# A change to a kernel

A Trainium2 kernel in raw Bass. Each change is traced through the code before it is run; then its result is given, and at the end why.

## The inputs

From the reference program:

~~~python
D_MODEL = 1024
BATCH = 1
SEQ = 1024
DEPTH = 1
N_MIXERS = 2
EPS = 1e-6
ATT_Q_HEADS = 16
ATT_KV_HEADS = 4
ATT_GROUP = ATT_Q_HEADS // ATT_KV_HEADS
ATT_HEAD_DIM = 64
WINDOW = 128
ATT_BLOCK = 128
REL_BUCKETS = 32
REL_MAX_DIST = 128
RET_HEADS = 4
RET_QK_DIM = D_MODEL // RET_HEADS
RET_V_DIM = 2 * RET_QK_DIM
RET_CHUNK = 128
ROPE_BASE = 10000.0
FFN_HIDDEN = -(-8 * D_MODEL // (3 * 256)) * 256
CHUNK = 64
N_MOD = 6
M_HEADS = 4
M_QK_DIM = 128
M_V_DIM = 256
M_QK_WIDTH = M_HEADS * M_QK_DIM
M_V_WIDTH = M_HEADS * M_V_DIM
CONV_WIDTH = 4
A_HEADS = 8
Q_LORA = 384
KV_LORA = 256
QK_NOPE = 128
QK_ROPE = 64
V_HEAD = 128
A_V_WIDTH = A_HEADS * V_HEAD
ROPE_THETA = 10000.0
Q_BLOCK = 128
N_BRANCHES = 2
IN_SIZES = (M_QK_WIDTH, M_QK_WIDTH, M_V_WIDTH, M_V_WIDTH, M_HEADS, M_HEADS,
            Q_LORA, KV_LORA, QK_ROPE, N_BRANCHES * D_MODEL)
D_IN = sum(IN_SIZES)
IN_SPLIT_POINTS = tuple(sum(IN_SIZES[:i + 1]) for i in range(len(IN_SIZES) - 1))
N_GROUPS = 4
def setup_inputs(seed=0):
    out = dict(first_inputs(seed))
    for name, value in second_inputs(seed + 1).items():
        if name != "x":
            out[name + "_2"] = value
    return out
def setup_inputs(seed=0):
    import zlib
    import numpy as np
    out = dict(_drawn_inputs(seed))
    spreads = {}
    factors = {'att_sink': 64.0,
     'mix_norm_pre': 3.931,
     'mix_norm_post': 2.864,
     'ffn_norm_pre': 2.675,
     'ffn_norm_post': 3.423,
     'mod_b_2': 3.458,
     'norm1_g_2': 8.0,
     'conv_b_2': 8.0,
     'igate_b_2': 64.0,
     'fgate_b_2': 7.545,
     'q_norm_g_2': 8.0,
     'kv_norm_g_2': 8.0,
     'w_uq_2': 3.751,
     'norm2_g_2': 5.39,
     'b_group_2': 7.762,
     'b_router_2': 8.0,
     'final_norm_g_2': 7.517}
    for name, (base, spread) in spreads.items():
        noise = np.random.default_rng([zlib.crc32(name.encode()), seed]).standard_normal(out[name].shape)
        drawn = base * np.exp(spread * noise) if base else spread * noise
        out[name] = __import__('jax').numpy.asarray(drawn.astype(out[name].dtype))
    for name, factor in factors.items():
        out[name] = (out[name] * factor).astype(out[name].dtype)
    return out
~~~

## The kernel

This version passes the check below. Parts that the changes do not touch are left out, as marked.

~~~python
from contextlib import ExitStack
import numpy as np
import concourse.bass as bass
from concourse import mybir
F32 = mybir.dt.float32
F32R = mybir.dt.float32r
I32 = mybir.dt.int32
U32 = mybir.dt.uint32
ACT = mybir.ActivationFunctionType
ALU = mybir.AluOpType
AX = mybir.AxisListType
P = 128
D = 1024
KD = D // P
S = 1024
NB = S // P
HALF = 512
# ... lines 18 to 20 left out
KIB = 1024
BASE = 16512
X_AT = BASE
A_AT = X_AT + 32 * KIB
B_AT = A_AT + 64 * KIB
W_AT = B_AT + 64 * KIB
C_AT = W_AT + 24 * KIB
FREE_AT = C_AT + 4 * KIB
# ... lines 29 to 33 left out
        self.psum = ctx.enter_context(nc.psum_tensor("psum", [P, 8, HALF], F32))
        at = C_AT
# ... lines 36 to 43 left out
    def place(self, name, shape, dt, at):
        return self.nc.alloc_sbuf_tensor_at(name, shape, dt, offset=at)
# ... lines 46 to 54 left out
        at = W_AT if raw_at else W_AT + 8 * kw
# ... lines 56 to 61 left out
    def __init__(self, chip, name, w_dram, cond_at, mod_at, places, cols=384, slots=1):
        self.chip, self.w_dram, self.cond_at, self.mod_at, self.COLS, self.slots = chip, w_dram, cond_at, mod_at, cols, slots
# ... lines 64 to 70 left out
        self.summed, self.turned = (chip.sem(f"{name}_{x}") for x in ("summed", "turned"))
# ... lines 72 to 126 left out
        at = self.mod_at
# ... lines 128 to 140 left out
def norm_modulate(chip, name, xs, n_k, n, load_x=None, update=None, gain=None, scale_col=None, shift_col=None,
# ... lines 142 to 171 left out
    with nc.Block() as block:
# ... lines 173 to 202 left out
        def _(act):
# ... lines 204 to 218 left out
            for k in range(n_k):
                if k % 2 == 0:
                    act.wait_ge(q["t"], k + 1)
                    free_ring(act, k)
                    if scale_col is not None:
                        nc.scalar.activation(full(k), tt[k % 4][:], ACT.Identity, scale=coef[:, k:k + 1],
                                             bias=chip.mod[:, shift_col + k:shift_col + k + 1]).then_inc(q["full_a"], 1)
                    else:
                        nc.scalar.activation(full(k), tt[k % 4][:], ACT.Identity, scale=coef[:, k:k + 1]).then_inc(q["full_a"], 1)
                if whole is None:
                    full_made(act, k)
                    nc.scalar.copy(hi[:, k, :], full(k)).then_inc(q["hi"], 1)
# ... lines 231 to 282 left out
def gemm(chip, name, w_dram, n_m, n_k, hi, lo, n, banks_read, on_act=None, on_dve=None, on_pool=None,
# ... lines 284 to 308 left out
    with nc.Block() as block:
# ... lines 310 to 327 left out
        def _(act):
            def split(slot, s, arrived):
                act.wait_ge(w_in[slot], arrived)
                act.wait_ge(used, s + 1)
                nc.scalar.copy(w_hi[:, slot, :], w_raw[:, slot, :]).then_inc(hi_made, 1)
# ... lines 333 to 415 left out
def project(chip, name, w_dram, n_k, hi, lo, n, y, acc, post_gain, gate_col, chunks=1, raw_at=None, load_x=None, beside=None, halves=None):
# ... lines 417 to 443 left out
    def on_act(act, j, u, sums, used, done):
# ... lines 445 to 447 left out
        if gate_col is None:
            nc.scalar.copy(tile_of(y, 2 * j + u), sums).then_inc(copied, 1)
# ... lines 450 to 511 left out
AH, AG, DH = 16, 4, 64
HPG = AH // AG
BAND = 3 * P
BIG = -8.0e30
def token_major(chip, pe, a_hi, a_lo, w_hi, w_lo, n_k, width, before, summed, bank=0):
# ... lines 517 to 525 left out
class BandWeights:
# ... lines 527 to 538 left out
    def split_hi(self, act, g, m):
        act.wait_ge(self.w_in[m % 2], (32 * g + 16 + 8 * m) if m != 1 else (16 * g + 16))
        self.nc.scalar.copy(self.hi[:, m, :], self.raw[:, m % 2, :]).then_inc(self.hi_made, 1)
# ... lines 542 to 545 left out
def opening(chip, A, h_hi, h_lo, v, bias, bias_table_dram, weights):
# ... lines 547 to 549 left out
    SH, SC = 0, KD
# ... lines 551 to 566 left out
    turned = chip.place("bias_turned", [P, AH, BAND], F32, B_AT + 32 * KIB)
# ... lines 568 to 576 left out
    with nc.Block() as block:
        @block.sync
        def _(sp):
# ... lines 580 to 602 left out
            src = bass.AP(tensor=bias_table_dram.tensor, offset=0, ap=[[1, P], [HALF, AH], [1, BAND]])
            sp.dma_start(turned[:], src).then_inc(q["spread"], 16)
            weights.load(sp, 0, 2)
        @block.gpsimd
        def _(pool):
            nc.gpsimd.memset(chip.ones[:], 1.0).then_inc(q["made"], 1)
            nc.gpsimd.memset(chip.eps[:], EPS).then_inc(q["made"], 1)
            nc.gpsimd.memset(chip.ident[:], 0.0).then_inc(q["zeroed"], 1)
            pool.wait_ge(q["zeroed"], 1)
# ... lines 612 to 660 left out
        def _(act):
# ... lines 662 to 670 left out
            nc.scalar.activation(rstd[:], chip.psum[:, 0:2, :].rearrange("p h t -> p (h t)"), ACT.Sqrt, scale=1.0 / D,
                                 bias=chip.eps[:, 0:1]).then_inc(q["root"], 1)
            act.wait_ge(q["sc_rows"], 1)
            nc.scalar.copy(sc_row[:], chip.psum[0:1, 2:4, :].rearrange("p h t -> p (h t)")).then_inc(q["sc_row"], 1)
            act.wait_ge(q["wv_in"], 16)
            nc.scalar.copy(v_hi[:], v_raw[:]).then_inc(q["v_hi"], 1)
            act.wait_ge(q["coef"], 1)
            for k in range(KD):
                if k % 2 == 0:
# ... lines 680 to 682 left out
                    nc.scalar.activation(full[k % 2][:], x[:, k, :], ACT.Identity, scale=coef[:, k:k + 1],
                                         bias=chip.mod[:, SH + k:SH + k + 1]).then_inc(q["full_a"], 1)
                full_made(act, k)
                nc.scalar.copy(h_hi[:, k, :], full[k % 2][:]).then_inc(q["hi"], 1)
# ... lines 687 to 692 left out
        def _(dve):
# ... lines 694 to 734 left out
                        dve.wait_ge(q["lo"], k - 1)
                        dve.wait_ge(q["hi"], k - 1)
                    v_.tensor_scalar(full[k % 2][:], x[:, k, :], coef[:, k:k + 1], chip.mod[:, SH + k:SH + k + 1],
                                     ALU.mult, ALU.add).then_inc(q["full_d"], 1)
                if k >= 1:
                    dve.wait_ge(q["hi"], k)
                    v_.tensor_tensor(h_lo[:, k - 1, :], full[(k - 1) % 2][:], h_hi[:, k - 1, :].bitcast(F32), ALU.subtract)\
                        .then_inc(q["lo"], 1)
            dve.wait_ge(q["spread"], 16)
            v_.tensor_copy(bias[:], turned[:, :, ::-1]).then_inc(q["bias"], 1)
# ... lines 745 to 753 stand in the diff
    pr = chip.place("ba_probs", [P, HPG, BAND + 1], F32, X_AT + 24 * KIB)
    stats = chip.place("ba_stats", [P, 4, 8], F32, FREE_AT + 12 * KIB + 256)
# ... lines 756 to 767 stand in the diff
        body(AG - 1, False)
    def band(n):
        lo, hi = max(0, n - 1), min(NB, n + 2)
        return lo, hi - lo, (lo - (n - 1)) * P
    with nc.Block() as block:
        @block.sync
        def _(sp):
            sp.dma_start(sinks[:], sink_dram.broadcast_to([P, AH])).then_inc(sink_in, 16)
            with sp.Fori(1, AG) as g:
                for m in range(3):
                    weights.load(sp, g, m)
        @block.gpsimd
        def _(pool):
            def body(g, more):
                pool.wait_ge(logits, NU * g + 2)
                nc.gpsimd.tensor_copy(bias_g[:], bias[:, ds(HPG * g, HPG), :]).then_inc(staged, 1)
                pool.wait_ge(probs, NU * g + 1)
                pool.wait_ge(pv_done, NU * g + 1)
                nc.gpsimd.tensor_copy(vg[:], v[:, :, ds(DH * g, DH)]).then_inc(staged, 1)
                nc.gpsimd.tensor_copy(lg[:, :, 0], sinks[:, ds(HPG * g, HPG)]).then_inc(staged, 1)
                if more:
                    for m in range(3):
                        weights.split_lo(pool, g + 1, m)
            pool.wait_ge(sink_in, 16)
            groups(pool, body)
        @block.scalar
        def _(act):
            act.sem_inc(pt_made, 2)
            act.sem_inc(y_written, 2)
            act.sem_inc(probs, 1)
            def split_hi(g, m):
# ... lines 799 to 821 stand in the diff
            groups(act, body)
        @block.vector
# ... lines 824 to 843 stand in the diff
                        dve.wait_ge(scored, NU * g + u + 1)
                        nc.vector.memset(nm, 0.0).then_inc(cleared, 1)
                        nc.vector.tensor_tensor_reduce(out=lg[:, i, 1:1 + nk * P], in0=chip.psum[:, 4 + u % 2, 0:nk * P],
                                                       in1=bias_g[:, i, j0:j0 + nk * P], scale=DH ** -0.5,
                                                       scalar=lg[:, i, 0:1], op0=ALU.add, op1=ALU.max,
                                                       accum_out=mx).then_inc(logits, 1)
# ... lines 850 to 857 stand in the diff
                        if i == 0:
                            dve.wait_ge(o_turned, NB * g + n + 1)
                        dve.wait_ge(rden_made, NU * g + w + 1)
                        nc.vector.tensor_scalar(o_tm[:, n % 2, i * DH:(i + 1) * DH], chip.psum[:, w % 2, 0:DH],
                                                stats[:, RD, w % 8:w % 8 + 1], None, ALU.mult).then_inc(scaled, 1)
            groups(dve, body)
        @block.tensor
        def _(pe):
            def project_tile(g, m):
                pe.wait_ge(lo_made, 3 * g + m + 2)
                for k in range(KD):
                    for p3, (w, a) in enumerate(((w_hi, h_hi), (w_hi, h_lo), (w_lo, h_hi))):
                        for h in range(2):
                            mm = nc.tensor.matmul(chip.psum[:, BANKS[m] + h, :], w[:, m, k * P:(k + 1) * P],
                                                  a[:, k, h * HALF:(h + 1) * HALF],
# ... lines 873 to 896 stand in the diff
                        for c in range(nk):
# ... lines 898 to 905 stand in the diff
                        for c in range(nk):
# ... lines 907 to 915 stand in the diff
                            mm = nc.tensor.transpose(chip.psum[:, 2 + n % 2, c * P:(c + 1) * P],
                                                     o_tm[:, n % 2, c * P:(c + 1) * P], chip.ident[:])
# ... lines 918 to 924 stand in the diff
    def __init__(self, chip, name, y, hi, lo, n_k, slot=0):
        self.nc, self.y, self.hi, self.lo, self.n_k, self.slot = chip.nc, y, hi, lo, n_k, slot
        self.hi_made, self.lo_made = chip.sem(name + "_hi_made"), chip.sem(name + "_lo_made")
    def on_act(self, act):
        for k in range(self.n_k):
            self.nc.scalar.copy(self.hi[:, k, :], self.y[:, k, :]).then_inc(self.hi_made, 1)
    def on_dve(self, dve):
        for k in range(self.n_k):
            dve.wait_ge(self.hi_made, k + 1)
            self.nc.vector.tensor_tensor(self.lo[:, k, :], self.y[:, k, :], self.hi[:, k, :].bitcast(F32),
# ... lines 935 to 941 left out
def latents(chip, w_dram, h_hi, h_lo, lat):
    nc = chip.nc
    copied = chip.sem("lat_copied")
    def on_act(act, j, u, sums, used, done):
        act.wait_ge(used, done)
        nc.scalar.copy(tile_of(lat, 2 * j + u), sums).then_inc(copied, 1)
    gemm(chip, "lat", w_dram, N_LAT, KD, h_hi, h_lo, S, lambda pe, j, u: pe.wait_ge(copied, 2 * j + u + 1),
         on_act=on_act, start={"act": lambda act: act.sem_inc(copied, 2)})
def rotary_key(chip, rope_dram, fold_dram, lat1, table, key):
    nc = chip.nc
    fold = chip.place("rk_fold", [P, P], F32, W_AT + 8 * KIB)
    turned = chip.place("rk_turned", [P, S], F32, W_AT + 12 * KIB)
# ... lines 954 to 957 left out
    def on_dve(dve):
        dve.wait_ge(loaded, 32)
        nc.vector.tensor_tensor(turned[:], lat1, table[:], ALU.mult).then_inc(made, 1)
        dve.wait_ge(folded, 1)
        nc.vector.tensor_copy(key[:], chip.psum[:, 4:6, :].rearrange("p h t -> p (h t)"))
    def on_pe(pe):
        pe.wait_ge(made, 1)
        for h in range(2):
            mm = nc.tensor.matmul(chip.psum[:, 4 + h, :], fold[:], turned[:, h * HALF:(h + 1) * HALF], start=True, stop=True)
        mm.then_inc(folded, 1)
    return on_sp, on_pe, on_dve
def latent_attention(chip, w_dram, cq, ckv, table, key, y):
# ... lines 970 to 978 left out
    pr = chip.place("la_pr", [P, 2, S], F32, FREE_AT)
    pt = chip.place("la_pt", [P, 2, S], F32, FREE_AT + 8 * KIB)
    o_tm = chip.place("la_o", [P, 2, P], F32, FREE_AT + 16 * KIB)
    stats = chip.place("la_stats", [P, 5, 4], F32, FREE_AT + 17 * KIB)
    names = ("w_in", "hi_made", "lo_made", "projected", "ready", "v_summed", "v_ready", "scored", "masked", "maxed", "negmax",
             "probs", "turned", "pt_a", "pt_b", "pv_done", "rden_made", "scaled", "o_turned", "y_written")
    (w_in, hi_made, lo_made, projected, ready, v_summed, v_ready, scored, masked, maxed, negmax, probs, turned, pt_a, pt_b,
     pv_done, rden_made, scaled, o_turned, y_written) = (chip.sem("la_" + s) for s in names)
    MX, NM, RS, RD = range(4)
# ... lines 988 to 994 left out
    with nc.Block() as block:
# ... lines 996 to 1007 left out
        def _(act):
            act.sem_inc(pt_a, 2)
            act.sem_inc(y_written, 2)
            def split_hi(h):
                act.wait_ge(w_in, 16 * h + 16)
                nc.scalar.copy(w_hi[:], raw[:]).then_inc(hi_made, 1)
            def body(h, more):
                act.wait_ge(projected, 3 * h + 1)
                nc.scalar.copy(q[:], two(0)).then_inc(ready, 1)
                act.wait_ge(projected, 3 * h + 3)
                nc.scalar.copy(k[:], two(0)).then_inc(ready, 1)
                for n in range(NB):
                    act.wait_ge(v_summed, NB * h + n + 1)
                    nc.scalar.copy(v[:, n, :], chip.psum[:, 6 + n % 2, 0:P]).then_inc(v_ready, 1)
                for u in range(NB + 4):
                    if more and u == 3:
                        split_hi(h + 1)
                    if u < NB:
                        w = (u + 1) * P
                        act.wait_ge(negmax, NB * h + u + 1)
                        nc.scalar.activation(pr[:, u % 2, 0:w], two(2 * (u % 2))[:, 0:w], ACT.Exp, scale=MLA_SCALE,
                                             bias=stats[:, NM, u % 4:u % 4 + 1],
                                             accum_out=stats[:, RS, u % 4:u % 4 + 1]).then_inc(probs, 1)
                    t = u - 1
                    if 0 <= t < NB:
                        w = min(HALF, (t + 1) * P)
                        act.wait_ge(turned, NB * h + t + 1)
                        nc.scalar.copy(pt[:, t % 2, 0:w], chip.psum[:, 4, 0:w]).then_inc(pt_a, 1)
# ... lines 1036 to 1040 left out
            act.sem_inc(probs, 1)
# ... lines 1042 to 1044 left out
        def _(dve):
            dve.sem_inc(scaled, 2)
            dve.sem_inc(pt_b, 1)
            with dve.Fori(0, MH) as h:
                dve.wait_ge(projected, 3 * h + 2)
                nc.vector.tensor_tensor(qr[:], two(2), table[:], ALU.mult).then_inc(ready, 1)
                for u in range(NB + 3):
                    b = u - 3
                    if b >= 0:
                        dve.wait_ge(pv_done, NB * h + b + 1)
                        nc.vector.reciprocal(stats[:, RD, b % 4:b % 4 + 1], stats[:, RS, b % 4:b % 4 + 1]).then_inc(rden_made, 1)
                        dve.wait_ge(o_turned, NB * h + b + 1)
                        dve.wait_ge(rden_made, NB * h + b + 1)
                        nc.vector.tensor_scalar(o_tm[:, b % 2, :], chip.psum[:, 6, (b % 2) * P:(b % 2 + 1) * P],
                                                stats[:, RD, b % 4:b % 4 + 1], None, ALU.mult).then_inc(scaled, 1)
                    if u < NB:
# ... lines 1061 to 1063 left out
                        dve.wait_ge(scored, NB * h + u + 1)
# ... lines 1065 to 1068 left out
                        nc.vector.tensor_scalar(st[NM], st[MX], -MLA_SCALE, None, ALU.mult).then_inc(negmax, 1)
                    t = u - 1
                    if DEEP <= t < NB:
                        w = (t + 1) * P - HALF
                        dve.wait_ge(turned, NB * h + t + 1)
                        nc.vector.tensor_copy(pt[:, t % 2, HALF:HALF + w], chip.psum[:, 5, 0:w]).then_inc(pt_b, 1)
        @block.tensor
        def _(pe):
            pe.sem_inc(o_turned, 2)
            with pe.Fori(0, MH) as h:
                pe.wait_ge(lo_made, h + 2)
                pe.wait_ge(probs, NB * h + 1)
                for m, (w0, n_k, (a_hi, a_lo)) in enumerate(((WQ, Q_K, cq), (WR, Q_K, cq), (WK, KV_K, ckv))):
# ... lines 1082 to 1089 left out
                    mm.then_inc(projected, 1)
                pe.wait_ge(scaled, NB * h + 2)
# ... lines 1092 to 1095 left out
                for u in range(NB + 4):
                    if u < NB:
                        if u >= 2:
                            pe.wait_ge(probs, NB * h + u)
# ... lines 1100 to 1104 left out
                        mm.then_inc(scored, 1)
                    t = u - 1
                    if 0 <= t < NB:
                        pe.wait_ge(probs, NB * h + t + 2)
# ... lines 1109 to 1114 left out
                        mm.then_inc(turned, 1)
                    b = u - 2
                    if 0 <= b < NB:
# ... lines 1118 to 1122 left out
                        pe.wait_ge(scaled, NB * h + b + 2)
# ... lines 1124 to 1128 left out
                    if b >= 0:
                        pe.wait_ge(scaled, NB * h + b + 3)
# ... lines 1131 to 1134 left out
class GateRows:
    ONE, LI, F, T, B, G, M = range(7)
    def __init__(self, chip, gates, bias_dram, rows_dram, g_cols):
        self.chip, self.gates, self.bias_dram, self.rows_dram, self.g_cols = chip, gates, bias_dram, rows_dram, g_cols
        self.r = chip.place("gr_rows", [XH, 7, S], F32, X_AT + 4 * KIB)
        self.bias = chip.place("gr_bias", [XH, 2], F32, FREE_AT + 16 * KIB)
# ... lines 1141 to 1143 left out
    def start_sp(self, sp):
        sp.dma_start(self.bias[:], self.bias_dram).then_inc(self.loaded, 16)
    def start_dve(self, dve):
        dve.memset(self.r[:, self.ONE, :], 1.0).then_inc(self.step, 1)
    def on_act(self, act, j, u):
        nc, r, step = self.chip.nc, self.r, self.step
        LI, F, T, G, M = self.LI, self.F, self.T, self.G, self.M
        if (j, u) == (1, 1):
            act.wait_ge(self.loaded, 16)
            nc.scalar.activation(r[:, LI, :], self.gates[0:XH, :], ACT.Identity, bias=self.bias[:, 0:1]).then_inc(step, 1)
            nc.scalar.activation(r[:, F, :], self.gates[32:32 + XH, :], ACT.Identity, bias=self.bias[:, 1:2]).then_inc(step, 1)
# ... lines 1155 to 1157 left out
            nc.scalar.activation(r[:, T, :], r[:, T, :], ACT.Exp, scale=-1.0).then_inc(step, 1)
# ... lines 1159 to 1161 left out
        elif (j, u) == (6, 1):
            act.wait_ge(step, 13)
            nc.scalar.activation(r[:, T, :], r[:, T, :], ACT.Exp, scale=-1.0).then_inc(step, 1)
# ... lines 1165 to 1197 left out
def mlstm(chip, w_dram, wv_dram, conv_dram, rows_dram, g_cols, h_hi, h_lo, y):
# ... lines 1199 to 1228 left out
    UNITS = [(c, j) for c in range(2) for j in range(4 * c + 4)]
    NU = len(UNITS)
# ... lines 1231 to 1241 left out
    with nc.Block() as block:
# ... lines 1243 to 1256 left out
        def _(pool):
# ... lines 1258 to 1273 left out
            def body(h, more):
                pool.wait_ge(s_["y_made"], 4 * h + 1)
                nc.gpsimd.tensor_copy(g_h[:], tile_of(g_cols, h)).then_inc(s_["staged"], 1)
                for i in range(2):
                    nc.gpsimd.tensor_copy(conv[:, i, :], tile_of(conv_all, XH * i + h)).then_inc(s_["staged"], 1)
# ... lines 1279 to 1293 left out
        def _(act):
            def split_tile(h, m, first=False):
                act.wait_ge(w_in[m % 2], 32 * h + 16 + 16 * (m // 2))
                if not first:
                    act.wait_ge(s_["projected"], NT * h + m - 1)
                nc.scalar.copy(w_hi[:, m % 2, :], raw[:, m % 2, :]).then_inc(s_["hi_made"], 1)
            def split_v(h):
                act.wait_ge(s_["vw_in"], 16 * h + 16)
                nc.scalar.copy(v_hi[:], v_raw[:]).then_inc(s_["v_hi_made"], 1)
            def body(h, more):
                for i in range(2):
                    act.wait_ge(s_["projected"], NT * h + i + 1)
                    act.wait_ge(s_["padded"], 2 * h + 2)
                    nc.scalar.copy(pre[:, i, TAPS:TAPS + S], two(2 * i)).then_inc(s_["pre_made"], 1)
                split_tile(h, 2)
                split_tile(h, 3)
                for n in range(NB):
# ... lines 1311 to 1314 left out
                    nc.scalar.copy(v[:, n, :], chip.psum[:, 4 + n % 2, 0:VW]).then_inc(s_["v_ready"], 1)
                for i in range(2):
                    act.wait_ge(s_["projected"], NT * h + 3 + i)
# ... lines 1318 to 1320 left out
                for u, (c, j) in enumerate(UNITS):
# ... lines 1322 to 1326 left out
                    if u >= 2:
                        act.wait_ge(s_["weighted"], NU * h + u)
                    own = P if DIAG[u] else 0
                    at = c * HALF + t0
                    if own:
                        nc.scalar.activation(ew[:, u % 2, 0:P], m_cut[:, at:at + P], ACT.Exp, scale=-1.0,
                                             bias=g_h[:, j:j + 1]).then_inc(s_["decay"], 1)
                    if w > own:
                        nc.scalar.activation(ew[:, u % 2, own:w], m_row[:, at + own:at + w], ACT.Exp, scale=-1.0,
                                             bias=g_h[:, j:j + 1]).then_inc(s_["decay"], 1)
# ... lines 1337 to 1341 left out
        def _(dve):
            def sums_of(i, c):
                return chip.psum[:, 2 + 3 * c + i, :]
            def floor_den(h, c):
                dve.wait_ge(s_["applied"], NU * h + (4, NU)[c])
# ... lines 1347 to 1372 left out
            with dve.Fori(0, XH) as h:
                dve.wait_ge(s_["staged"], 3 * h + 3)
# ... lines 1375 to 1386 left out
                for u, (c, j) in enumerate(UNITS):
                    t0, w = span(c, j)
                    dve.wait_ge(s_["scored"], NU * h + u + 1)
                    dve.wait_ge(s_["decay"], EXPS[-1] * h + EXPS[u])
                    if u >= 2:
                        dve.wait_ge(s_["applied"], NU * h + u - 1)
# ... lines 1393 to 1399 left out
        def _(pe):
            with pe.Fori(0, XH) as h:
                def project_tile(m):
                    pe.wait_ge(s_["lo_made"], NT * h + m + 2)
                    for k in range(KD):
                        for p3, (w, a) in enumerate(((w_hi, h_hi), (w_hi, h_lo), (w_lo, h_hi))):
                            for s in range(2):
                                mm = nc.tensor.matmul(chip.psum[:, 2 * (m % 2) + s, :], w[:, m % 2, k * P:(k + 1) * P],
                                                      a[:, k, s * HALF:(s + 1) * HALF],
                                                      start=(k == 0 and p3 == 0), stop=(k == KD - 1 and p3 == 2))
                    mm.then_inc(s_["projected"], 1)
                pe.wait_ge(s_["weighted"], NU * h + 1)
# ... lines 1412 to 1423 left out
                for u in range(NU + 1):
                    if u < NU:
                        c, j = UNITS[u]
                        t0, w = span(c, j)
                        if u >= 2:
                            pe.wait_ge(s_["weighted"], NU * h + u)
                        nc.tensor.matmul(chip.psum[:, u % 2, 0:w], qk[:, 1, j * P:(j + 1) * P],
                                         qk[:, 0, c * HALF + t0:c * HALF + t0 + w], start=True, stop=True).then_inc(s_["scored"], 1)
                    if u >= 1:
# ... lines 1433 to 1435 left out
                        pe.wait_ge(s_["weighted"], NU * h + x + 2)
# ... lines 1437 to 1441 left out
def merge(chip, name, w_dram, h, branch, out, part_dram, last, halves, beside=None):
# ... lines 1443 to 1502 left out
def gated_output(chip, w_dram, hi, lo, gate_col, load_x, halves, sums_dram):
# ... lines 1504 to 1508 left out
    halved, added, squared, summed, zero_made, zeroed = \
        (chip.sem("go_" + x) for x in ("halved", "added", "squared", "summed", "zero_made", "zeroed"))
# ... lines 1511 to 1552 left out
NE = G * EPG
# ... lines 1554 to 1557 left out
def norm_route(chip, gain, scale_col, shift_col, wr_dram, br_dram, h, h_tm_dram, x_tm, slot_w, more_rows, token_ids,
# ... lines 1559 to 1566 left out
    at = W_AT + 3 * KIB
# ... lines 1568 to 1583 left out
    at = FREE_AT + 16 * KIB
# ... lines 1585 to 1606 left out
    with nc.Block() as block:
# ... lines 1608 to 1647 left out
        def _(pe):
            def turn(t):
                if t >= 2:
                    pe.wait_ge(q["copied"], t - 1)
                src, i = (x, t) if t < NB else (h, t - NB)
# ... lines 1653 to 1700 left out
        def _(act):
            def copy(t):
                act.wait_ge(q["turned"], t + 1)
                i = t - NB
                if i >= 2:
                    act.wait_ge(t_stored[i % 2], 16 * (i // 2))
                nc.scalar.copy(x_tm[:, t, :] if t < NB else tm[:, i % 2, :], two(4 + 2 * (t % 2))).then_inc(q["copied"], 1)
            def whole(n):
                for k in range(KD):
                    act.wait_ge(q["t"], KD * n + k + 1)
                    nc.scalar.activation(half(h[:, k, :], n), tt[k % 4][:], ACT.Identity, scale=coef[:, k:k + 1],
                                         bias=chip.mod[:, shift_col + k:shift_col + k + 1]).then_inc(q["whole"], 1)
# ... lines 1713 to 1736 left out
        def _(dve):
# ... lines 1738 to 1758 left out
            dve.wait_ge(q["logits"], 1)
# ... lines 1760 to 1788 left out
            v.tensor_tensor(o32[:, 3, :, :], csum[:].rearrange("p e t -> p t e"), m, ALU.subtract).then_inc(q["before"], 1)
# ... lines 1790 to 1842 left out
def expert_order():
    order, own, more = [0, 1, 2], 3, NE
# ... lines 1845 to 1852 left out
class ExpertWeights:
# ... lines 1854 to 1869 left out
    def wait_in(self, engine, i, own, more):
        e = self.order[i]
        if e >= NE:
            engine.wait_ge(more, 16 * (e - NE + 1))
# ... lines 1874 to 1887 left out
def experts(chip, raw, xg, h_tm_dram, sums_dram, more_rows, token_ids, slot_w, weights, in_blk, of_blk, combine):
# ... lines 1889 to 1891 left out
    LAST = N_BLK - 1
# ... lines 1893 to 1924 left out
    with nc.Block() as block:
# ... lines 1926 to 2024 left out
        def _(act):
            def split_g(i, n):
# ... lines 2027 to 2030 left out
                nc.scalar.copy(cols(g_hi, n), cols(raw.g_raw[i % 3], n)).then_inc(q["g_hi_made"], 1)
            def split_d(i, n):
# ... lines 2033 to 2036 left out
                nc.scalar.copy(cols(d_hi, n), cols(raw.d_raw[i % 3], n)).then_inc(q["d_hi_made"], 1)
            def split_x(i):
# ... lines 2039 to 2041 left out
                nc.scalar.copy(flat(x_hi, i), psum_x).then_inc(q["x_hi_made"], 1)
            def split_a(i):
# ... lines 2044 to 2046 left out
                nc.scalar.copy(a_hi[:, i % 2, :], psum_a(i)).then_inc(q["a_hi_made"], 1)
# ... lines 2048 to 2052 left out
            def copy_out(i):
# ... lines 2054 to 2056 left out
                nc.scalar.copy(o[:, i % 2, :], psum_o).then_inc(q["o_made"], 1)
# ... lines 2058 to 2060 left out
            for i in range(N_BLK):
                more = i < LAST
# ... lines 2063 to 2080 left out
        def _(dve):
# ... lines 2082 to 2112 left out
            for i in range(N_BLK):
                more = i < LAST
# ... lines 2115 to 2129 left out
class Combine:
    def __init__(self, chip, x_tm, gate_r, sums_dram, final_dram, out_dram):
        self.chip, self.x_tm, self.gate_r, self.sums_dram, self.final_dram, self.out_dram = \
# ... lines 2133 to 2155 left out
    def on_act(self, act):
        nc, st = self.chip.nc, self.st
        nc.scalar.activation(self.warm[:], self.chip.ones[:, 0:1], ACT.Sqrt)
        for i in range(NB):
# ... lines 2160 to 2162 left out
            nc.scalar.activation(self.sq[:], self.mixed[:, i % 2, :], ACT.Square, accum_out=st[:, 0, i:i + 1]).then_inc(self.summed, 1)
# ... lines 2164 to 2192 left out
def two_blocks(nc, A):
    with ExitStack() as ctx:
        chip = Chip(nc, ctx)
# ... lines 2196 to 2206 left out
        bias = chip.place("bias", [P, AH, BAND], F32, X_AT)
# ... lines 2208 to 2268 left out
def layouts(I):
    def feature_tiles(w, chunks=1):
        n_k, n_m = w.shape[0] // P // chunks, w.shape[1] // P
        return w.reshape(chunks, n_k, P, n_m, P).transpose(3, 0, 2, 1, 4).reshape(n_m * chunks, P, n_k * P)
    def row_tiles(w):
        return w.reshape(-1, P, w.shape[1]).transpose(1, 0, 2).reshape(P, -1)
    def columns(v):
        return v.reshape(-1, P).T
    def modulation_steps(w, width):
        return w.reshape(KD, P, -1, width).transpose(2, 1, 0, 3).reshape(-1, P, KD * width)
    def swapped(w):
        return np.concatenate([w[:, w.shape[1] // 2:], w[:, :w.shape[1] // 2]], 1)
    def zeros(*shape):
        return np.zeros(shape, np.float32)
    rel = 255 - np.arange(HALF)
    far = np.abs(rel)
    near = 8
    log_bucket = near + (np.log(np.maximum(far, 1).astype(np.float32) / np.float32(near))
                         / np.float32(np.log(128 / near)) * np.float32(near)).astype(np.int32)
    bucket = np.where(rel > 0, 16, 0) + np.where(far < near, far, np.minimum(log_bucket, 15))
    onehot = (np.arange(32)[:, None] == bucket[None]).astype(np.float32)
    outside = np.tile(np.where(far <= 128, 0.0, BIG).astype(np.float32)[None], (AH, 1))
    w_qkv = I["att_w_qkv"][0]
    q_width, kv_width = AH * DH, AG * DH
    w_q = feature_tiles(w_qkv[:, :q_width]).reshape(AG, 2, P, D)
    w_k = w_qkv[:, q_width:q_width + kv_width].reshape(D, AG, 1, DH).repeat(2, 2).reshape(D, AG * P)
    w_k = feature_tiles(w_k).reshape(AG, 1, P, D)
    fi = I["ffn_w_in"][0]
    ffn_in = np.stack([fi[:, :FFN].reshape(D, KF, P), fi[:, FFN:].reshape(D, KF, P)], 2).reshape(D, 2 * FFN)
    w = I["w_in_2"][0]
    w_mq, w_mk, w_mv, w_mo, w_gi, w_gf, w_cq, w_ckv, w_kr, w_gm, w_ga = np.split(
        w, np.cumsum([XH * P, XH * P, D, D, XH, XH, Q_K * P, KV_K * P, 64, D]), axis=1)
    w_lat = np.concatenate([w_gi, zeros(D, 32 - XH), w_gf, zeros(D, P - 32 - XH), w_kr, swapped(w_kr), w_cq, w_ckv], 1)
    uq = I["w_uq_2"][0].reshape(Q_K * P, MH, P + 64)
    ukv = I["w_ukv_2"][0].reshape(KV_K * P, MH, 2 * P)
    w_la = np.stack([np.concatenate([row_tiles(uq[:, i, :P]),
                                     row_tiles(np.concatenate([uq[:, i, P:], swapped(uq[:, i, P:])], 1)),
                                     row_tiles(ukv[:, i, :P]), row_tiles(ukv[:, i, P:])], 1) for i in range(MH)])
    inv_freq = (1.0 / (np.float32(10000.0) ** (np.arange(0, 64, 2, dtype=np.float32) / np.float32(64)))).astype(np.float32)
    angle = np.arange(S, dtype=np.float32)[:, None] * inv_freq[None]
    cos, sin = np.cos(angle).T, np.sin(angle).T
    def merge_tiles(w_gate, w_branch):
        return np.stack([feature_tiles(w_gate), feature_tiles(w_branch)], 1).reshape(2 * KD, P, D)
    t_q, t_k, t_o = feature_tiles(w_mq), feature_tiles(w_mk), feature_tiles(w_mo)
    w_ml = np.stack([np.stack([t_q[i], t_k[i], t_o[2 * i], t_o[2 * i + 1]]) for i in range(XH)]).reshape(4 * XH, P, D)
    def expert_rows(w):
        return w.reshape(NE, -1, P, w.shape[2]).transpose(0, 2, 1, 3).reshape(NE, P, -1)
    gains = [columns(I[k][0]) for k in ("mix_norm_pre", "mix_norm_post", "ffn_norm_pre", "ffn_norm_post",
                                        "norm1_g_2", "norm2_g_2", "q_norm_g_2", "kv_norm_g_2")]
    return {
        "xT": I["x"][0].T,
        "gains": np.concatenate(gains + [zeros(P, KD - Q_K - KV_K + KD)], 1),
        "mod_w": modulation_steps(I["ada_w"][0][:, :2 * D], D),
        "mod_w1": modulation_steps(I["ada_w"][0][:, 2 * D:], 512), "mod_w2": modulation_steps(I["mod_w_2"][0], 384),
# ... lines 2323 to 2329 stand in the diff
        "w_lat": feature_tiles(w_lat), "w_la": w_la,
        "rope": np.concatenate([cos, cos, -sin, sin]).astype(np.float32),
        "fold": np.tile(np.eye(64, dtype=np.float32), (2, 2)),
        "w_merge_a": merge_tiles(w_ga, I["w_branch_a_2"][0]), "w_merge_m": merge_tiles(w_gm, I["w_branch_m_2"][0]),
        "gate_bias": np.stack([I["igate_b_2"][0], I["fgate_b_2"][0]], 1),
        "w_ml": w_ml, "w_mlv": np.stack([row_tiles(w_mv[:, i * XV * P:(i + 1) * XV * P]) for i in range(XH)]),
        "conv": np.concatenate([I["conv_w_2"][0], I["conv_b_2"]], 0).reshape(TAPS + 1, 2 * XH, P).transpose(2, 1, 0),
        "w_out": feature_tiles(I["w_out_2"][0]),
        "w_route": row_tiles(np.concatenate([I["w_group_2"][0], I["w_router_2"][0]], 1)),
        "b_route": np.concatenate([I["b_group_2"], I["b_router_2"]], 1).T,
        "w_experts_gu": expert_rows(np.concatenate([I["w_expert_gate_2"][0], I["w_expert_up_2"][0]], 2)).reshape(NE * P, -1),
        "w_experts_d": expert_rows(I["w_expert_down_2"][0]).reshape(NE * P, -1),
        "final_gain": I["final_norm_g_2"].reshape(1, D),
    }
def kernel(**inputs):
# ... lines 2345 to 2348 left out
    for name, a in layouts({k: np.asarray(v) for k, v in inputs.items()}).items():
        a = np.ascontiguousarray(a)
# ... lines 2351 to 2355 left out
    return r.results[0]["out_0_dram"].reshape(1, S, D)
~~~

## The check

Each version is built for the chip and then run in the instruction-level simulator with its race detector on. The run must end, and the outputs must be finite and agree with the reference within bounds. A version can fail by a data race, a semaphore race, a deadlock, NaN or inf, wrong values, a read of memory that it has not written, or a refusal by the build. The simulator fills memory that was never written with NaN and refuses most reads of bytes that still belong to an earlier tile.

## Change 1, to the kernel above

~~~diff
--- before.py
+++ after.py
@@ -745,9 +745,10 @@
 def band_attention(chip, weights, sink_dram, h_hi, h_lo, bias, v, y):
     nc = chip.nc
     NU = NB * HPG
+    NP = NU // 2
     w_hi, w_lo, hi_made, lo_made = weights.hi, weights.lo, weights.hi_made, weights.lo_made
     q = chip.place("ba_q", [P, 2, S], F32, B_AT)
-    kz = chip.place("ba_k", [P, 2, S], F32, B_AT + 8 * KIB)
+    kd = chip.place("ba_k", [P, S], F32, B_AT + 8 * KIB)
     sinks = chip.place("ba_sinks", [P, AH], F32, FREE_AT)
     bias_g = chip.place("ba_bias", [P, HPG, BAND], F32, FREE_AT + 128)
     lg = chip.place("ba_logits", [P, HPG, BAND + 1], F32, FREE_AT + 6 * KIB + 128)
@@ -756,12 +757,12 @@
     pt = chip.place("ba_pt", [P, 2, BAND], F32, FREE_AT + 12 * KIB + 512)
     vg = chip.place("ba_v", [P, NB, DH], F32, FREE_AT + 17 * KIB + 512)
     o_tm = chip.place("ba_o", [P, 2, HPG * DH], F32, FREE_AT + 15 * KIB + 512)
-    (sink_in, zeroed, cleared, projected, qk_ready, staged, scored, logits, negmax, probs, turned, pt_made,
+    (sink_in, cleared, projected, qk_ready, staged, scored, logits, negmax, probs, turned, pt_made,
      pv_done, rden_made, scaled, o_turned, y_written) = (chip.sem("ba_" + s) for s in (
-         "sink_in", "zeroed", "cleared", "projected", "qk_ready", "staged", "scored", "logits", "negmax",
+         "sink_in", "cleared", "projected", "qk_ready", "staged", "scored", "logits", "negmax",
          "probs", "turned", "pt_made", "pv_done", "rden_made", "scaled", "o_turned", "y_written"))
     MX, NM, RS, RD = range(4)
-    BANKS = (4, 2, 0)
+    BANKS = (4, 0, 2)
     def groups(engine, body):
         with engine.Fori(0, AG - 1) as g:
             body(g, True)
@@ -799,23 +800,23 @@
                 act.wait_ge(projected, 3 * g + m - 2)
                 weights.split_hi(act, g, m)
             def body(g, more):
-                for u in range(NU + 10):
-                    if more and u in (6, 10, 14):
-                        split_hi(g + 1, (6, 10, 14).index(u))
-                    if u < NU:
-                        n, i = divmod(u, HPG)
-                        w = 1 + band(n)[1] * P
-                        act.wait_ge(negmax, NU * g + u + 1)
-                        nc.scalar.activation(pr[:, i, 0:w], lg[:, i, 0:w], ACT.Exp, bias=stats[:, NM, u % 8:u % 8 + 1],
-                                             accum_out=stats[:, RS, u % 8:u % 8 + 1]).then_inc(probs, 1)
-                    t = u - 2
-                    if 0 <= t < NU:
-                        w = band(t // HPG)[1] * P
-                        act.wait_ge(turned, NU * g + t + 1)
-                        nc.scalar.copy(pt[:, t % 2, 0:w], chip.psum[:, 6 + t % 2, 0:w]).then_inc(pt_made, 1)
-                    b = u - 9
-                    if b >= 0 and b % HPG == 0 and b // HPG < NB:
-                        n = b // HPG
+                for p in range(NP + 3):
+                    if more and p in (3, 5, 7):
+                        split_hi(g + 1, (3, 5, 7).index(p))
+                    for u in (2 * p, 2 * p + 1):
+                        if u < NU:
+                            n, i = divmod(u, HPG)
+                            w = 1 + band(n)[1] * P
+                            act.wait_ge(negmax, NU * g + u + 1)
+                            nc.scalar.activation(pr[:, i, 0:w], lg[:, i, 0:w], ACT.Exp, bias=stats[:, NM, u % 8:u % 8 + 1],
+                                                 accum_out=stats[:, RS, u % 8:u % 8 + 1]).then_inc(probs, 1)
+                    for t in (2 * p - 2, 2 * p - 1):
+                        if 0 <= t < NU:
+                            w = band(t // HPG)[1] * P
+                            act.wait_ge(turned, NU * g + t + 1)
+                            nc.scalar.copy(pt[:, t % 2, 0:w], chip.psum[:, 6 + t % 2, 0:w]).then_inc(pt_made, 1)
+                    n = p // 2 - 2
+                    if n >= 0 and p % 2 == 0:
                         act.wait_ge(o_turned, NB * g + n + 3)
                         nc.scalar.copy(y[:, ds(2 * g, 2), n * P:(n + 1) * P],
                                        chip.psum[:, 2 + n % 2, 0:2 * P].rearrange("p (c t) -> p c t", c=2)).then_inc(y_written, 1)
@@ -824,20 +825,16 @@
         def _(dve):
             dve.sem_inc(logits, 2)
             dve.sem_inc(scaled, 2)
-            nc.vector.memset(kz[DH:P, 0, :], 0.0).then_inc(zeroed, 1)
-            nc.vector.memset(kz[0:DH, 1, :], 0.0).then_inc(zeroed, 1)
             def body(g, more):
                 for m in range(3):
                     dve.wait_ge(projected, 3 * g + m + 1)
                     src = chip.psum[:, BANKS[m]:BANKS[m] + 2, :].rearrange("p h t -> p (h t)")
-                    if m < 2:
-                        nc.vector.tensor_copy(q[:, m, :], src).then_inc(qk_ready, 1)
-                    else:
-                        nc.vector.tensor_copy(kz[0:DH, 0, :], src[0:DH, :]).then_inc(qk_ready, 1)
-                        nc.vector.tensor_copy(kz[DH:P, 1, :], src[DH:P, :]).then_inc(qk_ready, 1)
+                    nc.vector.tensor_copy((q[:, 0, :], kd[:], q[:, 1, :])[m], src).then_inc(qk_ready, 1)
                 dve.wait_ge(staged, 3 * g + 3)
-                for u in range(NU + 4):
-                    if u < NU:
+                for p in range(NP + 2):
+                    for u in (2 * p, 2 * p + 1):
+                        if u >= NU:
+                            continue
                         n, i = divmod(u, HPG)
                         _, nk, j0 = band(n)
                         mx, nm = stats[:, MX, u % 8:u % 8 + 1], stats[:, NM, u % 8:u % 8 + 1]
@@ -850,8 +847,9 @@
                         dve.wait_ge(logits, NU * g + u + 3)
                         dve.wait_ge(cleared, NU * g + u + 1)
                         nc.vector.tensor_scalar(nm, mx, -1.0, None, ALU.mult).then_inc(negmax, 1)
-                    w = u - 4
-                    if 0 <= w:
+                    for w in (2 * p - 4, 2 * p - 3):
+                        if w < 0:
+                            continue
                         n, i = divmod(w, HPG)
                         dve.wait_ge(pv_done, NU * g + w + 2)
                         nc.vector.reciprocal(stats[:, RD, w % 8:w % 8 + 1], stats[:, RS, w % 8:w % 8 + 1]).then_inc(rden_made, 1)
@@ -873,24 +871,24 @@
                                                   start=(k == 0 and p3 == 0), stop=(k == KD - 1 and p3 == 2))
                 mm.then_inc(projected, 1)
             def body(g, more):
+                pe.wait_ge(scaled, NU * g + 2)
+                project_tile(g, 1)
                 pe.wait_ge(y_written, NB * g + 2)
-                project_tile(g, 1)
-                pe.wait_ge(scaled, NU * g + 2)
                 project_tile(g, 2)
-                for u in range(NU + 10):
-                    if more and u == NU + 1:
-                        pe.wait_ge(logits, NU * g + NU + 2)
-                        project_tile(g + 1, 0)
-                    if u < NU:
-                        n, i = divmod(u, HPG)
+                for p in range(NP + 3):
+                    if p < NP:
+                        n, m = divmod(p, 2)
                         b0, nk, _ = band(n)
-                        if u == 0:
-                            pe.wait_ge(qk_ready, 4 * g + 4)
-                        pe.wait_ge(logits, NU * g + u + 1)
-                        nc.tensor.matmul(chip.psum[:, 4 + u % 2, 0:nk * P], q[:, i // 2, n * P:(n + 1) * P],
-                                         kz[:, i % 2, b0 * P:(b0 + nk) * P], start=True, stop=True).then_inc(scored, 1)
-                    t = u - 2
-                    if 0 <= t < NU:
+                        if p < 2:
+                            pe.wait_ge(qk_ready, 3 * g + 2 + m)
+                        pe.wait_ge(logits, NU * g + 2 * p + 2)
+                        for i in range(2):
+                            rows = slice(i * DH, (i + 1) * DH)
+                            nc.tensor.matmul(chip.psum[:, 4 + i, 0:nk * P], q[rows, m, n * P:(n + 1) * P],
+                                             kd[rows, b0 * P:(b0 + nk) * P], start=True, stop=True).then_inc(scored, 1)
+                    for t in (2 * p - 2, 2 * p - 1):
+                        if not 0 <= t < NU:
+                            continue
                         i, nk = t % HPG, band(t // HPG)[1]
                         pe.wait_ge(probs, NU * g + t + 2)
                         pe.wait_ge(pt_made, NU * g + t + 1)
@@ -898,8 +896,9 @@
                             mm = nc.tensor.transpose(chip.psum[:, 6 + t % 2, c * P:(c + 1) * P],
                                                      pr[:, i, 1 + c * P:1 + (c + 1) * P], chip.ident[:])
                         mm.then_inc(turned, 1)
-                    w = u - 3
-                    if 0 <= w < NU:
+                    for w in (2 * p - 4, 2 * p - 3):
+                        if not 0 <= w < NU:
+                            continue
                         b0, nk, _ = band(w // HPG)
                         pe.wait_ge(pt_made, NU * g + w + 3)
                         pe.wait_ge(scaled, NU * g + w + 1)
@@ -907,9 +906,11 @@
                             mm = nc.tensor.matmul(chip.psum[:, w % 2, 0:DH], pt[:, w % 2, c * P:(c + 1) * P],
                                                   vg[:, b0 + c, :], start=(c == 0), stop=(c == nk - 1))
                         mm.then_inc(pv_done, 1)
-                    b = u - 8
-                    if b >= 0 and b % HPG == 0 and b // HPG < NB:
-                        n = b // HPG
+                    if more and p == NP + 1:
+                        pe.wait_ge(logits, NU * g + NU + 2)
+                        project_tile(g + 1, 0)
+                    n = p // 2 - 2
+                    if n >= 0 and p % 2 == 0:
                         pe.wait_ge(scaled, NU * g + HPG * n + HPG + 2)
                         pe.wait_ge(y_written, NB * g + n + 1)
                         for c in range(2):
@@ -918,7 +919,6 @@
                         mm.then_inc(o_turned, 1)
             pe.sem_inc(o_turned, 2)
             pe.sem_inc(pv_done, 1)
-            pe.wait_ge(zeroed, 2)
             project_tile(0, 0)
             groups(pe, body)
 class Halves:
@@ -2323,7 +2323,7 @@
         "mod_b": np.concatenate([columns(I["ada_b"][0]), columns(I["mod_b_2"][0])], 1),
         "conds": np.concatenate([columns(I["c"][0]), columns(I["c_2"][0])], 1),
         "rel": I["rel_bias"], "onehot": onehot, "outside": outside,
-        "band_wqk": np.concatenate([w_q, w_k], 1).reshape(3 * AG, P, D),
+        "band_wqk": np.concatenate([w_q[:, 0:1], w_k, w_q[:, 1:2]], 1).reshape(3 * AG, P, D),
         "band_wv": row_tiles(w_qkv[:, q_width + kv_width:]), "sink": I["att_sink"],
         "wo": feature_tiles(I["att_w_o"][0]),
         "ffn_in": feature_tiles(ffn_in), "ffn_out": feature_tiles(I["ffn_w_out"][0], 2),
~~~

### Trace

1. The diff, hunk by hunk.
- `kz` [P,2,S] becomes `kd` [P,S] at the same offset. `NP = NU // 2` = 16.
- The `zeroed` semaphore goes. `BANKS` becomes (4, 0, 2).
- ACT: loops over pairs `p` in 0..18. Touches `pr`, `lg`, `stats`, `pt`, banks 6/7, banks 2/3, `y`.
- DVE: the two memsets go, there is one copy per projected tile, and the loop is by pairs.
- PE: projection order and guards change, scores become two 64-row matmuls into banks 4 and 5, transposes and PV go by pairs, and `project_tile(g + 1, 0)` moves to p = 17.
- Startup: `pe.wait_ge(zeroed, 2)` goes.
- Layout: the weight order becomes q0, k, q1.

2. Is the new weight order carried through? `w_q[:, 0:1]` and `w_q[:, 1:2]` are each (4,1,P,D), as is `w_k`, so the reshape to 12 tiles holds. DVE stores m = 0, 1, 2 to `q[:, 0, :]`, `kd[:]`, `q[:, 1, :]`, all [128,1024]. `w_k` repeats each 64-wide head twice, so both halves of `kd` hold the same K. Head 2m+i sits in rows 64i..64i+63 of `q[:, m]`. The matmul uses `q[rows, m, ...]` and `kd[rows, ...]`, a contraction over exactly those 64 rows, and u = 4n+2m+i = 2p+i. The arithmetic matches.

3. Is the 64-row matmul legal? Both operands start at partition 0 or 64, which the Trainium skill's "TensorE: Matmul & The Clock Gate" allows as row positions. The two row tiles may overlap in time, but i = 0 writes bank 4 and i = 1 writes bank 5, so no bank is shared between them. With `kz` gone, nothing needs the zeros or the `zeroed` wait.

4. `qk_ready` counts. DVE now gives 3 per group. PE waits for `3 * g + 2 + m`: at p = 0 that is 3g+2 (q0 and kd), at p = 1 it is 3g+3 (q1). Later pairs stay covered. The first PV writes bank 0 at p = 2, after kd was copied out of 0/1. The first output transpose writes bank 2 at p = 4, after q1 was copied out of 2/3.

5. Projection guards. Tile 1 writes banks 0/1 after `scaled >= NU * g + 2`; with the initial 2, that is every scale of the previous group. Tile 2 writes 2/3 after `y_written >= NB * g + 2`, every y copy of the previous group. Tile 0 writes 4/5 after `logits >= NU * g + NU + 2`, every logit of the group. All three are exact.

6. Score banks. Before pair p, PE waits `logits >= NU * g + 2 * p + 2`, meaning u = 2p-1 is done. At p = 1 that is 4 in group 0: the initial 2 plus u = 0, 1. Banks 4 and 5 are both free.

7. `lg` and `pr` have four slots with no wait named for reuse. For u = 2p+1, slot reuse needs u-4 = 2p-3 finished. Score pair p comes on PE after the transposes of pair p-1, which reach t = 2p-3 and waited `probs >= NU * g + t + 2`. PE completes matmuls in program order, so `scored` covers both the exp read of `lg` and the transpose read of `pr`. At p = 2, u = 5 needs t = 1, which was turned at p = 1. This closes with no margin. The `stats` slots have depth 8 and close by the same chain.

8. `pt` has only two slots: `pt = chip.place("ba_pt", [P, 2, BAND], ...)`. ACT writes `pt[:, t % 2, 0:w]` after `act.wait_ge(turned, NU * g + t + 1)` alone. Does `turned(t)` still imply that PV(t-2), the slot's last reader, is done?
- Before: at step u, PE turned t = u-2 and then did PV w = u-3. For t = 2 at u = 4, PV(0) had been issued at u = 3, ahead of that transpose. `turned(2)` implied PV(0) complete.
- After: in pair p, PE issues transposes t = 2p-2, 2p-1, then PV w = 2p-4, 2p-3. At p = 2 the order is T(2), T(3), PV(0), PV(1). T(2) increments `turned` to 3 before PV(0) is issued.

9. Does another wait hold ACT back? At p = 2 ACT first does exp u = 4, 5, which need `negmax` 5 and 6. These come from DVE after the scores of p = 2, and PE issues those before T(2). Then it waits `turned >= 3` and copies bank 6 over `pt[:, 0]`. DVE at p = 2 handles w = 0 only after its logits for u = 4 and 5, so `negmax` does not depend on PV(0). No ACT wait names `pv_done` or `scaled`.

10. Does PE hold itself back in the other direction? T(2) waits `pt_made >= 3`: the initial 2 plus pt(0) written, which says the slot is full, not that it was read. PV(0) waits `pt_made >= NU * g + w + 3` = 3 and `scaled >= 1`; both say nothing about pt(2). PV(0) reads `pt[:, 0, c*P:...]` while ACT's copy for t = 2 writes the same bytes with only T(2) behind it. PE still has T(3), itself two 128-column transposes, in front of PV(0). The write and the read are unordered. PV(1) against pt(3) in slot 1 is the same: `turned(3)` comes from the instruction just before PV(0), so ACT's write can meet PV(1).

11. A middle trip, p = 8: T(14), T(15), then PV(12), PV(13), with pt(14) over pt(12) in slot 0. Near the end, p = 16: T(30), T(31), PV(28), PV(29), and the same overlap. At p = 17 there are no transposes, so PV(30) and PV(31) are clean. The fault recurs in nearly every pair of every group.

12. Remaining places: a deadlock? PV(2p-4) needs `scaled` of 2p-6, made by DVE in pair p-1, after PE's pair p-1. Output n comes at p = 2n+4 and needs scale 4n+3, made at DVE p = 2n+3 from a PV issued in that same PE pair. `o_tm` block n is written at DVE p = 2n+2 and needs output n-2, issued at PE p = 2n. ACT's y copy at p = 2n+4 follows. The last is p = 18, n = 7. `split_hi` for g+1 waits `projected` 3g+m+1, already reached in group g. No cycle is found.

13. Weighing. The layout, counts, banks and row slices hold, and no hang appears. The fault is the two-slot `pt`: moving both transposes ahead of both PVs removed the order that `turned` used to give. It is met first at p = 2 of group 0. Overwritten probabilities would also damage values, but the race detector should stop at the unordered pair of accesses first. The forecast is a data race on `ba_pt` between the scalar copy and the PV matmul.

Verdict before the run: it fails with a data race (chance of passing: 4 in 100).

### Result

The version failed with a data race.

~~~text
RaceCondition: Single-core race (core 0)
WRITE(ba_pt_589) without proper synchronization with prior op READ(ba_pt_589) which is PE instruction #392, but this WRITE is only synchronized with PE instructions through #389.
Prior Instruction I-2140 :  PE Matmult wait:S[ba_scaled]>=R[PE_tmp_2112] out=[dt.float32@psum_set:[[4096, 128], [1, 64]]] in=[dt.float32@ba_v_590_set:[[512, 128], [1, 64]], dt.float32@ba_pt_589_set:[[768, 128], [1, 128]]] start_tensor_calc=True stop_tensor_calc=False tile_size=(128, 128) tile_position=(0, 0) 
Current Instruction I-730 : ACT TensorCopy wait:S[ba_turned]>=R[Activation_tmp_709] out=[dt.float32@ba_pt_589_set:[[768, 128], [1, 256]]] in=[dt.float32@psum_set+3072:[[4096, 128], [1, 256]]]  update:S[ba_pt_made]++1
~~~

## Trying a fix

Steps 8 to 10 found it: I-730 is the scalar copy into `pt`, waiting on `ba_turned` alone; I-2140, PE #392, is the first PV matmul still reading that slot. PE is covered only through #389. The copy needs PV(t-2) finished, a `pv_done` count of `NU * g + t`.

~~~diff
--- before.py
+++ after.py
@@ -815,4 +815,5 @@
                             w = band(t // HPG)[1] * P
                             act.wait_ge(turned, NU * g + t + 1)
+                            act.wait_ge(pv_done, NU * g + t)
                             nc.scalar.copy(pt[:, t % 2, 0:w], chip.psum[:, 6 + t % 2, 0:w]).then_inc(pt_made, 1)
                     n = p // 2 - 2
~~~

With the initial 1, PV(t-2) brings `pv_done` to `NU * g + t`, so both slots are covered, at group starts too. PE reaches PV(2p-4) needing only probabilities copied and scales made in pair p-1, and T(2p-1) needs only pt(2p-3); the new wait closes no cycle. The remaining risk is a second race hidden by this one, but the `lg`, `pr`, `stats` and bank guards recount cleanly. Chance of passing: 88 in 100.

The patched version passed the check.

The run confirms, in the simulator, that the `pv_done` wait closes the race with no deadlock; the patched version was not run on a chip. It cures the fault and asks for exactly the slot's last reader. The forecast's "needs only pt(2p-3)" is false: T(2p-1) also waits on `probs` for the exp of 2p-1, made in pair p-1. Its "needing only" for PV(2p-4) is false as well: up to p = 15, PE first passes score pair p, which waits on the logits of 2p-1, also made in pair p-1. Neither wait depends on pair p's copies, so no cycle follows.

## Why change 1 failed

The deciding rule, from the code, is that a wait on a PE count covers, of PE's own work, only what PE issued up to the increment. The same ACT copy was safe in the passing kernel because PE did transpose u-2 and then PV u-3, so `turned` implied that the slot's last reader was done. The Trainium skill's "The Big Picture" calls unsynchronised access a real hazard, so a chip could compute wrong values; not run.

The trace in hindsight. Steps 8 to 10 decided it, and they hold.

Step 7 is false in one place: the `stats` slots "close by the same chain". That chain covers the exp and transpose reads, not DVE's reads of RS and RD. Those can close through `pe.wait_ge(scaled, NU * g + w + 1)`: at w = 2p-5, before score pair p, it gives scale 2p-7, exactly u-8 for u = 2p+1.

The pass of the patched version settles, for the simulator, the doubts on row slices, banks, `qk_ready` counts and deadlock.

To carry over. When the work of an engine that completes in order, such as PE, is regrouped so that producers issue ahead of the consumers of earlier items, recheck each ring buffer whose writer relies on the producer's semaphore. For each slot, ask whether the last read is still issued before that increment, or whether another of the writer's waits covers it.
